# A change to a kernel

A Trainium2 kernel in Tile. Each change is traced through the code before it is run; then its result is given, and at the end why.

## The inputs

From the reference program:

~~~python
D_MODEL = 2048
BATCH = 1
SEQ = 256
DEPTH = 1
DEC_BATCH = 8
DEC_SEQ = 8
PAST_LEN = 2048
PAGE_SIZE = 128
D_SSM = D_MODEL // 2
SSM_GROUP = 16
N_SSM_GROUPS = D_SSM // SSM_GROUP
SSM_STATE = 64
D_CONV = D_MODEL // 2
CONV_WIDTH = 31
D_IN_PROJ = D_SSM + 2 * D_CONV + 2 * D_MODEL
N_EXPERT_GROUPS = 4
EXPERTS_PER_GROUP = 8
N_EXPERTS = N_EXPERT_GROUPS * EXPERTS_PER_GROUP
TOP_K_IN_GROUP = 2
D_EXPERT = D_MODEL // 8
ALPHA = (2 * DEPTH) ** 0.25
BETA = (8 * DEPTH) ** -0.25
LN_EPS = 1e-5
ADA_CHUNKS = 6
kernel_name = "gated_s5_conformer_hmoe_decoder_step"
_first_inputs = setup_inputs
_narrow_inputs = setup_inputs
~~~

The reference program's inputs, by name, type and shape:

~~~text
x_prompt: float32 [1, 256, 2048]
x_sample: float32 [8, 8, 2048]
c_prompt: float32 [1, 2048]
c_sample: float32 [8, 2048]
state_ssm_re: float32 [1, 8, 64, 64]
state_ssm_im: float32 [1, 8, 64, 64]
state_conv: float32 [1, 8, 30, 1024]
w_ada: float32 [1, 2048, 12288]
b_ada: float32 [1, 12288]
w_in: float32 [1, 2048, 7168]
ssm_a_re: float32 [1, 64, 64]
ssm_a_im: float32 [1, 64, 64]
ssm_log_dt: float32 [1, 64]
ssm_b_re: float32 [1, 64, 64, 16]
ssm_b_im: float32 [1, 64, 64, 16]
ssm_c_re: float32 [1, 64, 16, 64]
ssm_c_im: float32 [1, 64, 16, 64]
ssm_d: float32 [1, 1024]
w_s5_val: float32 [1, 1024, 2048]
w_s5_gate: float32 [1, 1024, 2048]
conv_w: float32 [1, 31, 1024]
conv_b: float32 [1, 1024]
conv_ln_g: float32 [1, 1024]
conv_ln_b: float32 [1, 1024]
w_conv_pw: float32 [1, 1024, 2048]
w_out: float32 [1, 2048, 2048]
ln1_g: float32 [1, 2048]
ln1_b: float32 [1, 2048]
moe_w_group: float32 [1, 2048, 4]
moe_b_group: float32 [1, 4]
moe_w_router: float32 [1, 2048, 32]
moe_b_router: float32 [1, 32]
moe_w_up: float32 [1, 32, 2048, 256]
moe_w_gate: float32 [1, 32, 2048, 256]
moe_w_down: float32 [1, 32, 256, 2048]
ln2_g: float32 [1, 2048]
ln2_b: float32 [1, 2048]
~~~

## The kernel

This version passes the check below. Parts that the changes do not touch are left out, as marked.

~~~python
import contextlib
import itertools
import math
import numpy as np
import concourse.bass as bass
import concourse.tile as tile
from concourse import mybir
F32 = mybir.dt.float32
F32R = mybir.dt.float32r
BF = mybir.dt.bfloat16
I32 = mybir.dt.int32
AF = mybir.ActivationFunctionType
# ... lines 13 to 16 left out
D = 2048
KT = D // 128
# ... lines 19 to 21 left out
T = SEQ + NB * TS
# ... lines 23 to 36 left out
TOK = ((0, 128), (128, 128), (256, 64))
# ... lines 38 to 83 left out
C_ID, C_TAU, C_N = 0, 128, 192
# ... lines 85 to 122 left out
def bc(ap, shape):
    return ap.to_broadcast(shape)
def build(tc, A, O):
    nc = tc.nc
    V, S, GP, PE, SY = nc.vector, nc.scalar, nc.gpsimd, nc.tensor, nc.sync
# ... lines 128 to 137 left out
    _, pp = pool(name="pp", bufs=1, space=PSUM)
    _, p0 = pool(name="p0", bufs=1)
    cmr1, pr1 = pool(name="pr1", bufs=1, side="right")
    cmr2, pr2 = pool(name="pr2", bufs=1, side="right")
    cma, pa = pool(name="pa", bufs=1)
    def acc():
        return pp.tile([128, 512], F32, name="acc", tag="acc", bufs=4)
    def s5p(name="s5p"):
        return pp.tile([128, 512], F32, name=name, tag="s5p", bufs=2)
    def tpp(name="tpp"):
        return pp.tile([128, 512], F32, name=name, tag="tpp", bufs=1)
    def stg(name="stg", shape=(128, T), dt=F32):
        return pa.tile(list(shape), dt, name=name, tag="stg", bufs=7)
    def mm(out, l, r, a, b, skip=True):
        return PE.matmul(out, lhsT=l, rhs=r, start=a, stop=b, skip_group_check=skip)
# ... lines 153 to 155 left out
    S.dma_start(out=kc, in_=A["kc"])
    ident = kc[:, C_ID:C_ID + 128]
# ... lines 158 to 160 left out
    ada = p0.tile([128, 96, NS], F32, name="ada", tag="ada")
    scT = p0.tile([128, KT, 32], F32, name="scT", tag="scT")
    bT = p0.tile([128, 96], F32, name="bT", tag="bT")
    vT = p0.tile([128, 64], F32, name="vT")
    pair = p0.tile([128, 512], F32, name="pair", tag="g2")[:, 0:64]
    pv_ = ident.rearrange("p (a h s) -> p a h s", a=2, h=2)
# ... lines 167 to 178 left out
    w_in = A["w_in"][0].rearrange("(k p) m -> p k m", p=128)
# ... lines 180 to 184 left out
        return pa.tile([128, 1024], F32, name="raw", tag="raw", bufs=4)
# ... lines 186 to 188 left out
    xt = [pr2.tile([128, D], F32, name=f"xt{i}", tag=("Wa", "Wb", "S")[i]) for i in range(3)]
    def x_load():
        for i, (t0, n) in enumerate(TOK):
            if i < 2:
                SY.dma_start(out=xt[i], in_=A["x_prompt"][0, t0:t0 + n])
            else:
                SY.dma_start(out=xt[i][:n], in_=A["x_sample"].rearrange("b s d -> (b s) d"))
    GP.memset(scT, 0.0)
    S.activation(cN[:, 0:128], cN[:, 0:128], AF.Silu)
    S.activation(cN[:KT, 128:256], cN[:KT, 128:256], AF.Silu)
    ps = tpp()
    PE.transpose(ps[:, 0:128], cN[:, 0:128], ident)
    PE.transpose(ps[:, 128:144], cN[:KT, 128:256], ident[:KT, :KT])
    V.tensor_copy(scT[:, :, 1:NS].rearrange("p k b -> p b k"), ps[:, 0:128].rearrange("p (b k) -> p b k", b=NB))
    V.tensor_copy(scT[:, :, 0], ps[:, 128:144])
    def bias_rows():
        bn = stg("bn")
        S.dma_start(out=bn[:96, :128], in_=A["b_ada"][0].rearrange("(k p) -> k p", p=128))
        ps = tpp()
        PE.transpose(ps[:, :96], bn[:96, :128], ident[:96, :96])
        V.tensor_copy(bT, ps[:, :96])
        for part in (1, 4):
            V.tensor_scalar(bT[:, 16 * part:16 * part + 16], bT[:, 16 * part:16 * part + 16], 1.0, None, op0=OP.add)
    def four(ops):
        lead = mm(*ops[0])
        with tc.issue_after(lead.ins), tc.high_priority(offset=3000):
            for x in ops[1:]:
                mm(*x)
    rawu = pa.tile([128, 2560], F32, name="rawu", tag="U")
    more = [rawu[:, 1024 * i:1024 * i + 1024] for i in range(2)]
    more.append(pa.tile([128, 1024], F32, name="rawc", tag="ct"))
    begun = itertools.count()
    turn = []
    def in_turn(o, i):
        with tc.issue_after(turn[0]) if turn else contextlib.nullcontext():
            turn[:] = [SY.dma_start(out=o, in_=i).ins]
    def ada_load(cols, k):
        i = next(begun) % 8
        raw = more[i // 2] if i % 2 and i < 7 and len(more) else raw_tile()
        if cols[1] == cols[0] + 512:
            in_turn(raw, w_ada[:, k, cols[0]:cols[0] + 1024])
        else:
            for a, c in enumerate(cols):
                in_turn(raw[:, 512 * a:512 * a + 512], w_ada[:, k, c:c + 512])
        return raw
    def ada_set(cols):
        ps = pp.tile([128, 512], F32, name="adp", tag="adp", bufs=1)
        for k in range(0, KT, 2):
            raws = [ada_load(cols, k + h) for h in range(2)]
            four([(ps[64 * a + 32 * h:64 * a + 32 * h + 32, :], scT[:, k + h, :], raws[h][:, 512 * a:512 * a + 512],
                   k == 0, k == KT - 2) for h, a in ((1, 1), (0, 0), (0, 1), (1, 0))])
            yield
            yield
        es = [stg("ae")[:, :256] for i in range(2)]
        for i, e in enumerate(es):
            S.copy(e, ps[:, 256 * i:256 * i + 256])
        yield
        tp = tpp()
        for i in range(4):
            mm(tp[:, 64 * i:64 * i + 64], es[i // 2][:, 128 * (i % 2):128 * (i % 2) + 128], pair, True, True)
        tv = tp[:, :256].rearrange("p (i a s) -> p a i s", i=4, a=2)
        for a, c in enumerate(cols):
            f = c // 128
            tt(ada[:, f:f + 4, :], tv[:, a, :, :NS], bc(bT[:, f:f + 4, None], [128, 4, NS]), op=OP.add)
        yield
    def rstd_(v, tmp, y):
        ts(v, v, EPS, None, op0=OP.add)
        root = S.activation(tmp, v, AF.Sqrt)
        V.reciprocal(y, tmp)
        tt(tmp, y, y, op=OP.mult)
        tt(tmp, tmp, v, op=OP.mult)
        ts(tmp, tmp, -0.5, 1.5, op0=OP.mult, op1=OP.add)
        tt(y, y, tmp, op=OP.mult)
        return root
    xnT = [pr2.tile([128, 8, T], F32, name=f"xnT{h}", tag=("Y0", "Y1")[h]) for h in range(2)]
    sdb = p0.tile([128, T], F32, name="sdb", tag="sdb")
    def ln0():
        st = stg("st")
        mv = stg("mv")
        for i, (t0, n) in enumerate(TOK):
            for c in range(4):
                V.bn_stats(st[:n, 24 * i + 6 * c:24 * i + 6 * c + 6], xt[i][:n, 512 * c:512 * c + 512])
            V.bn_aggr(mv[:n, 2 * i:2 * i + 2], st[:n, 24 * i:24 * i + 24].rearrange("p (c s) -> p c s", s=6))
            rstd_(mv[:n, 2 * i + 1:2 * i + 2], mv[:n, 16 + i:17 + i], mv[:n, 8 + i:9 + i])
# ... lines 273 to 278 stand in the diff
            for i, (t0, n) in enumerate(TOK):
# ... lines 280 to 290 stand in the diff
        ts(out[:, :SEQ], src[:, :SEQ], gain[:, 0:1], shift[:, 0:1], op0=OP.mult, op1=OP.add)
        o, s = (a[:, SEQ:T].rearrange("p (b t) -> p b t", b=NB) for a in (out, src))
        tt(o, s, bc(gain[:, 1:NS, None], [128, NB, TS]), op=OP.mult)
        tt(o, o, bc(shift[:, 1:NS, None], [128, NB, TS]), op=OP.add)
    def make_h(k):
        h = stg("h")[:, :T]
        modulate(h, xnT[k // 8][:, k % 8, :], ada[:, 16 + k, :], ada[:, k, :])
        S.copy(h_hi[:, k, :], h)
        tt(h_lo[:, k, :], h, h_hi[:, k, :].bitcast(F32), op=OP.subtract)
    cst = {}
    def exp_(out, x, a, b, c):
        ts(x, x, -87.0, 88.0, op0=OP.max, op1=OP.min)
        ts(a, x, 1.4426950408889634, 12582912.0, op0=OP.mult, op1=OP.add)
        ts(a, a, 12582912.0, None, op0=OP.subtract)
        stt(b, a, -0.693145751953125, x, op0=OP.mult, op1=OP.add)
        stt(b, a, -1.42860682030941723e-6, b, op0=OP.mult, op1=OP.add)
        ts(a, a, 127.0, 8388608.0, op0=OP.add, op1=OP.mult)
        V.tensor_copy(c, a)
        ts(out, b, 1.0 / 5040, None, op0=OP.mult)
        for f in (720, 120, 24, 6, 2, 1):
            stt(out, out, 1.0 / f, b, op0=OP.add, op1=OP.mult)
        ts(out, out, 1.0, None, op0=OP.add)
        tt(out, out, c.bitcast(F32), op=OP.mult)
    def s5_setup():
        misc = pa.tile([128, 1280], F32, name="misc", tag="us")
        pr, vn, h0s = misc[:, 0:130], misc[:, 256:384], misc[:, 512:1024]
        GP.dma_start(out=pr[0:32, :128], in_=A["ssm_a_re"][0].rearrange("(q h) p -> q (h p)", h=2))
        GP.dma_start(out=pr[32:64, :128], in_=A["ssm_a_im"][0].rearrange("(q h) p -> q (h p)", h=2))
        GP.dma_start(out=pr[64:96, 128:130], in_=A["ssm_log_dt"][0].rearrange("(q h) -> q h", h=2))
        V.tensor_copy(pr[64:96, :128].rearrange("q (h p) -> q h p", h=2), bc(pr[64:96, 128:130, None], [32, 2, 64]))
        ps = tpp()
        PE.transpose(ps[:, :96], pr[:96, :128], ident[:96, :96])
        are, aim, ldt = sp[:, 0, :], sp[:, 1, :], sp[:, 2, :]
        V.tensor_copy(sp[:, 0:3, :], ps[:, :96].rearrange("p (a q) -> p a q", a=3))
        w = pa.tile([128, 16, 32], F32, name="w5", tag="mk")
        w = [w[:, i, :] for i in range(16)]
        wi = w[10].bitcast(I32)
        dt_, mag, phi, cm, sm, kre, kim = w[0], sp[:, 3, :], w[1], sp[:, 4, :], sp[:, 5, :], sp[:, 6, :], sp[:, 7, :]
        exp_(dt_, ldt, w[2], w[3], wi)
        tt(w[4], dt_, are, op=OP.mult)
        exp_(mag, w[4], w[2], w[3], wi)
        tt(phi, dt_, aim, op=OP.mult)
        yield 5000
        ph = w[11].bitcast(F32R)
        V.tensor_copy(ph, phi)
        tt(w[5], phi, ph.bitcast(F32), op=OP.subtract)
        cos = pr1.tile([128, NQ, 64], F32, name="cos", tag="ta")
        sin = pr1.tile([128, NQ, 64], F32, name="sin", tag="tb")
        a = pr2.tile([128, NQ, 64], F32, name="ta_", tag="Wa")
        b = pr2.tile([128, NQ, 64], F32, name="tb_", tag="Wb")
        n = pr2.tile([128, NQ, 64], F32, name="tn_", tag="S")
        tb = bc(tau[:, None, :], [128, NQ, 64])
        tt(a, bc(ph.bitcast(F32)[:, :, None], [128, NQ, 64]), tb, op=OP.mult)
        yield 2400
        tt(b, bc(w[5][:, :, None], [128, NQ, 64]), tb, op=OP.mult)
        yield 2200
        tt(n, a, b, op=OP.add)
        yield 2200
        ts(n, n, 1.0 / (2 * math.pi), 12582912.0, op0=OP.mult, op1=OP.add)
        ts(n, n, 12582912.0, None, op0=OP.subtract)
        yield 2600
        c1 = 6.28125
        c2 = float(np.float32(np.round((2 * math.pi - c1) * 2 ** 20) / 2 ** 20))
        c3 = 2 * math.pi - c1 - c2
        for c in (c1, c2, c3):
            stt(a, n, -c, a, op0=OP.mult, op1=OP.add)
            yield 2200
        tt(a, a, b, op=OP.add)
        yield 2200
        ts(a, a, 3.1415925, -3.1415925, op0=OP.min, op1=OP.max)
        S.activation(sin, a, AF.Sin)
        yield 1300
        stt(n, a, -1.0, a, op0=OP.mult, op1=OP.max)
        ts(n, n, -1.0, math.pi / 2, op0=OP.mult, op1=OP.add)
        S.activation(cos, n, AF.Sin)
        yield 3500
        cst["cos"], cst["sin"] = cos, sin
        tt(cm, mag, cos[:, :, 63], op=OP.mult)
        tt(sm, mag, sin[:, :, 63], op=OP.mult)
        abr, abi, den, t1 = w[4], w[5], w[6], w[7]
# ... lines 371 to 373 left out
        tt(den, are, are, op=OP.mult)
# ... lines 375 to 377 left out
        tt(kre, abr, are, op=OP.mult)
# ... lines 379 to 381 left out
        tt(kim, abi, are, op=OP.mult)
# ... lines 383 to 391 left out
        kr, ki = (bc(x[:, None, :, None], [128, 2, NQ, 16]) for x in (kre, kim))
# ... lines 393 to 406 left out
        for f2 in range(4):
            ps = tpp()
            for i in range(4):
                PE.transpose(ps[:, 128 * i:128 * i + 128], pad[:, 2 * f2 + i // 2, i % 2, :], ident)
            bh, bl = (pr2.tile([128, 512], F32R, name=n, tag="pd", bufs=2) for n in ("bh", "bl"))
            S.copy(bh, ps)
# ... lines 413 to 425 left out
        for r in range(2):
            for f4 in range(2):
                ps = tpp()
                for i in range(4):
                    PE.transpose(ps[:, 128 * i:128 * i + 128], cN[:, r, 4 * f4 + i].rearrange("p d k -> p (d k)"), ident)
# ... lines 431 to 440 left out
        ps = tpp()
        PE.transpose(ps[:, :64], vn[:64, :128], ident[:64, :64])
# ... lines 443 to 447 left out
            v = A[nm][0].rearrange("b (q h) p -> (b q) (h p)", h=2)
            for i in range(2):
                GP.dma_start(out=h0s[:, 256 * r + 128 * i:256 * r + 128 * i + 128], in_=v[128 * i:128 * i + 128])
        yield 0
        ps = tpp()
        for i in range(4):
            PE.transpose(ps[:, 128 * i:128 * i + 128], h0s[:, 128 * i:128 * i + 128], ident)
        V.tensor_copy(h0.rearrange("p r b q -> p (r b q)"), ps)
        yield 500
    def split(raw_ap, n):
        hi = pa.tile([128, 1024], F32R, name="whi", tag="whi", bufs=2)
        lo = pa.tile([128, 1024], F32R, name="wlo", tag="wlo", bufs=2)
        with tc.high_priority(offset=100):
            S.copy(hi[:, :n], raw_ap)
            tt(lo[:, :n], raw_ap, hi[:, :n].bitcast(F32), op=OP.subtract)
        return hi, lo
    def mm3(ps, hi, lo, xh, xl, first, last):
        mm(ps, hi, xh, first, False)
        mm(ps, hi, xl, False, False)
        mm(ps, lo, xh, False, last)
    def gemm(wv, c0, nk, xh, xl, evac):
        pss = []
        def load(k0):
            raw = raw_tile()
            SY.dma_start(out=raw.rearrange("p (k m) -> p k m", k=4), in_=wv[:, k0:k0 + 4, c0:c0 + 256])
            return split(raw, 1024)
        def prod(k0, hi, lo):
            if not pss:
                pss.extend(acc() for _ in range(2))
            for k4 in range(4):
                k = k0 + k4
                for m in range(2):
                    c = 256 * k4 + 128 * m
                    mm3(pss[m][:, :T], hi[:, c:c + 128], lo[:, c:c + 128], xh(k), xl(k), k == 0, k == nk - 1)
            if k == nk - 1:
                for m in range(2):
                    evac(c0 // 128 + m, pss[m][:, :T])
        for k0 in range(0, nk, 4):
            yield load, prod, k0
    class Side:
        def __init__(self, *g):
            self.g, self.debt = list(g), 0.0
        def give(self, ns):
            self.debt += ns
            while self.g and self.debt > 0:
                c = next(self.g[0], None)
                if c is None:
                    self.g.pop(0)
                else:
                    self.debt -= c
            if not self.g:
                self.debt = 0.0
        def flush(self):
            self.give(1e12)
    hh = (lambda k: h_hi[:, k, :]), (lambda k: h_lo[:, k, :])
    first = [acc() for _ in range(4)] + [s5p() for _ in range(2)]
    def k_outer(k):
        make_h(k)
        raw = raw_tile()
        SY.dma_start(out=raw[:, :768], in_=w_in[:, k, 0:768])
        hi, lo = split(raw[:, :768], 768)
        for m in range(6):
            mm3(first[m][:, :T], hi[:, 128 * m:128 * m + 128], lo[:, 128 * m:128 * m + 128],
                hh[0](k), hh[1](k), k == 0, k == KT - 1)
    cwn = pa.tile([32, DS], F32, name="cwn", tag="whi", bufs=2)
    GP.dma_start(out=cwn[:CW], in_=A["conv_w"][0])
    def taps():
        ps = tpp()
        pick = ident[:CW, 0:32].rearrange("p (r s) -> p s r", s=4)
        for c in range(8):
            for j in range(4):
                x = 32 * c + 8 * j
                for s in range(4):
                    mm(ps[32 * s:32 * s + 32, x:x + 8], cwn[:CW, 128 * c + 32 * j:128 * c + 32 * j + 32], pick[:, s, :],
                       True, True)
        V.tensor_copy(cwS.rearrange("p c j r -> p (c j r)"), ps[:, :256])
        V.tensor_reduce(oneh, ident.rearrange("p (a c) -> p c a", a=4), axis=AX, op=OP.add)
    setup, norm = Side(s5_setup()), ln0()
    for q in range(4):
        for i, _ in enumerate(ada_set([D + 512 * q, 512 * q])):
# ... lines 528 to 542 stand in the diff
    for k in range(12, 16):
        k_outer(k)
    setup.flush()
    def ev_us(j, ps):
        uf = stg("uf")[:, :T]
        uh, ul = stg("uh", (128, T), F32R), stg("ul", (128, T), F32R)
        S.copy(uf, ps)
        S.dma_start(out=us_d[j], in_=uf)
        S.copy(uh, ps)
        tt(ul, ps, uh.bitcast(F32), op=OP.subtract)
        for x, part in enumerate((uh, ul)):
            sp_ = GP.dma_start(out=u_d[x, j], in_=part)
        if j == 7:
            with tc.issue_after(sp_.ins):
                for h in range(2):
                    GP.dma_start(out=xT_d[8 * h:8 * h + 8].rearrange("k p t -> p k t"), in_=xnT[h])
                GP.dma_start(out=O["conv_s"][0, :, 0:CW - 1 - TS], in_=A["state_conv"][0, :, TS:CW - 1])
    for m in range(6):
        ev_us(m, first[m][:, :T])
    uca, pds, later = {}, {}, []
    sc = A["state_conv"][0].rearrange("(i b) t c -> (b t) i c", i=2)
    def ev_ua(j, ps):
        c = j - 8
        uca[c] = stg("uca")
        S.copy(uca[c][:, :T], ps)
        pd = pds[c] = pr2.tile([128, PW], F32, name="pd", tag="pd", bufs=2)
        GP.dma_start(out=pd[:4 * (CW - 1), 32:288].rearrange("p (i c) -> p i c", i=2), in_=sc[:, :, 128 * c:128 * c + 128])
    def ev_ub(j, ps):
        c = j - 16
        s = stg("ucb")
        S.activation(s[:, :T], ps, AF.Sigmoid)
        a, pd = uca.pop(c), pds.pop(c)
        tt(a[:, :T], a[:, :T], s[:, :T], op=OP.mult)
        def tail():
            ps_ = pd[:, PS:PS + NB * PB].rearrange("p (b t) -> p b t", b=NB)
            tp = tpp()
            for i in range(2):
                PE.transpose(tp[:, 120 * i:120 * i + 120], pd[:120, 32 + 128 * i:160 + 128 * i], ident[:120, :120])
            S.copy(ps_[:, :, 0:CW - 1], tp[:, :240].rearrange("p (b t) -> p b t", b=NB))
            S.copy(ps_[:, :, CW - 1:], a[:, SEQ:T].rearrange("p (b t) -> p b t", b=NB))
            S.copy(pd[:, CW - 1:PS], a[:, :SEQ])
            GP.memset(pd[:, 0:CW - 1], 0.0)
            GP.memset(pd[:, PW - 2:], 0.0)
            GP.dma_start(out=up_d[c], in_=pd)
            tp = tpp()
            PE.transpose(tp[:94, :128], a[:, 226:320], ident)
            e = stg("uce")
            V.tensor_copy(e[:94, :128], tp[:94, :128])
            GP.dma_start(out=e_d[:, 128 * c:128 * c + 128], in_=e[:94, :128])
        later.append(tail)
    def ev_g(j, ps):
        s = stg("gt")
        S.activation(s[:, :T], ps, AF.Sigmoid)
        S.dma_start(out=gt_d[j - 24], in_=s[:, :T])
    y_hl = {}
    spare = {}
    def s5():
        cos, sin, Cl, h0 = (cst[k] for k in ("cos", "sin", "Cl", "h0"))
        mag, cm, sm = sp[:, 3, :], sp[:, 4, :], sp[:, 5, :]
        fp = p0.tile([128, 2, NQ], F32, name="fp")
        def load(ft):
            Bs = pr2.tile([128, 4, 2, 128], F32R, name="Bs", tag="Bq", bufs=1)
            us = pa.tile([128, 4, T], F32R, name="us", tag="us")
            for q in range(4):
                rows = slice(32 * q, 32 * q + 32)
                GP.dma_start(out=Bs[rows].rearrange("r j x s -> r j (x s)"),
                             in_=B_d[q // 2, ft].rearrange("(j r) s -> r j s", r=32))
                GP.dma_start(out=us[rows], in_=u_d[q % 2, ft].rearrange("(j r) t -> r j t", r=32))
            return Bs, us
        stack = load(0)
        yield 8000
        spare["T"] = pr2.tile([128, 1920], F32, name="s5T", tag="T")
        spare["S"] = pr2.tile([128, 2048], F32, name="s5S", tag="S")
        tA, tB = (spare[k][:, :1280].rearrange("p (s q t) -> p s q t", s=5, q=4) for k in "TS")
        y_hl["hi"] = pr2.tile([128, 8, T], F32R, name="y_hi", tag="Y0")
        y_hl["lo"] = pr2.tile([128, 8, T], F32R, name="y_lo", tag="Y1")
        for b in range(4):
            q0 = 8 * b
            W = (pr2.tile([128, 5, 8, 64], F32, name="Wre", tag="Wa"),
                 pr2.tile([128, 5, 8, 64], F32, name="Wim", tag="Wb"))
            mk = pa.tile([128, 8, 64], F32, name="mk", tag="mk")
            V.tensor_copy(mk, bc(mag[:, q0:q0 + 8, None], [128, 8, 64]))
            V.memset(mk[:, :, 0:1], 0.0)
            yield 1600
            def tab(x, w, qs):
                if w == 0:
                    return bc(x[:, None, qs, :], [128, 4, 4, 64])
                return bc(x[:, qs, None, 0:TS], [128, 4, NB, TS])
# ... lines 631 to 634 left out
            for f in range(2):
                ft = 2 * b + f
                Bs, us = stack
                for j in range(4):
                    for r in range(2):
                        ps = s5p()
                        mm(ps[:, :T], Bs[:, j, r, :], us[:, j, :], True, True)
                        S.copy(W[r][:, :, 4 * f + j, :], ps[:, :T].rearrange("p (s t) -> p s t", s=5))
# ... lines 643 to 678 left out
            for r in range(2):
                ws = W[r][:, 4].rearrange("p q (s t) -> p q s t", s=NB)
                tv = t3[:, r, :64].rearrange("p (q s) -> p q s", q=8)
                tt(tv, bc(mag[:, q0:q0 + 8, None], [128, 8, NB]),
# ... lines 683 to 687 left out
            for f in range(2):
# ... lines 689 to 702 left out
                py = tpp("py")
# ... lines 704 to 714 left out
                S.copy(y_hl["hi"][:, ft, :], yg[:, :T])
                tt(y_hl["lo"][:, ft, :], yg[:, :T], y_hl["hi"][:, ft, :].bitcast(F32), op=OP.subtract)
                yield 900
        for r, (np_, ns_) in enumerate((("re_p", "re_s"), ("im_p", "im_s"))):
            tp = tpp()
            e = stg("fe")
            PE.transpose(tp[:32, :128], fp[:, r, :], ident)
            V.tensor_copy(e[:32, :128], tp[:32, :128])
            GP.dma_start(out=O[np_][0, 0].rearrange("(q h) p -> q (h p)", h=2), in_=e[:32, :128])
            for i in range(2):
                tp = tpp()
                PE.transpose(tp[:, :128], h0[:, r, 4 * i:4 * i + 4, :].rearrange("p b q -> p (b q)"), ident)
# ... lines 727 to 734 left out
    def conv():
        for c in range(8):
            gt(wide, bc(cwS[:, c, :, :, None], [128, 4, 8, 32]), bc(oneh[:, None, None, :], [128, 4, 8, 32]), op=OP.mult)
            for t0, n, o0, m in ((0, CW - 3 + SEQ, 0, SEQ), (PS, NB * PB - 2, SEQ, NB * TS)):
                xs = [spare[k][:, 1280 + 304 * i:1584 + 304 * i] for k in "TS" for i in range(2)]
                for j, x in enumerate(xs):
                    v = up_d[c, 32 * j:32 * j + 32, t0:t0 + n]
                    GP.dma_start(out=x[:, :n], in_=bass.AP(v.tensor, v.offset, [[1, 4]] + list(v.ap)))
                yield 3500
                ps, lead = s5p("cv"), None
# ... lines 745 to 756 left out
    def conv_norm():
# ... lines 758 to 760 left out
        ps = s5p()
# ... lines 762 to 766 left out
        ps = s5p()
# ... lines 768 to 772 left out
            mm(ps[:, :T], ones, sq, c == 0, c == 7)
        yield 1500
        va, tm = stg("cva")[:, :T], stg("ctm")[:, :T]
        rs = wide.rearrange("p j r x -> p (j r x)")[:, :T]
        ts(va, ps[:, :T], 1.0 / DS, None, op0=OP.mult)
        rstd_(va, tm, rs)
        yield 4500
        for c in range(8):
            v = vf[:, c, :]
            tt(v, v, rs, op=OP.mult)
            S.activation(v, v, AF.Silu, bias=vT[:, 24 + c:25 + c], scale=vT[:, 16 + c:17 + c])
            yield 450
    def conv_out():
        v_ = pa.tile([128, 2, 8, T], F32R, name="vhl", tag="H1")
        vv["hi"], vv["lo"] = v_[:, 0], v_[:, 1]
        for c in range(8):
            S.copy(vv["hi"][:, c, :], vf[:, c, :])
            tt(vv["lo"][:, c, :], vf[:, c, :], vv["hi"][:, c, :].bitcast(F32), op=OP.subtract)
            yield 450
    ahead, due = [], []
    def run_main(gens, sides=(), extra=None, before=None):
        def last():
            if ahead:
                prod, k0, hl, fn, sd, ev = ahead.pop()
                if fn:
                    fn()
                due.extend(later)
                later.clear()
                prod(k0, *hl)
                while due:
                    due.pop(0)()
                for x, ns in sd:
                    x.give(ns)
                if ev:
                    ev.give(1.0)
        for g in gens:
            for load, prod, k0 in g:
                hl = load(k0)
                last()
                ahead.append((prod, k0, hl, before, sides, extra))
                before = None
        if not gens:
            last()
    def chain(*gs):
        for g in gs:
            yield from g
    g2 = []
    def ada_g2():
        psg = pp.tile([128, 512], F32, name="adp", tag="adp", bufs=1)
        for k in range(KT + 1):
            raws = []
            for i in range(2):
                raw, c = raw_tile(), 5 * D + 1024 * i
                if k < KT:
                    in_turn(raw, w_ada[:, k, c:c + 1024])
                else:
                    in_turn(raw[0:1], A["b_ada"][0:1, c:c + 1024])
                raws.append(raw)
            r = slice(0, 128 if k < KT else 1)
            four([(psg[32 * j:32 * j + 32, :], scT[:, k, :] if k < KT else ones[0:1, 0:32],
                   raws[j // 2][r, 512 * (j % 2):512 * (j % 2) + 512], k == 0, k == KT) for j in (3, 0, 1, 2)])
            if k < KT:
                yield
                yield
        g2.extend(p0.tile([128, 512], F32R, name="g2hl", tag=t) for t in ("g2", "scT"))
        for b in range(4):
            x, r, o = g2[b % 2], slice(32 * b, 32 * b + 32), 32 * (b + 1 - 2 * (b % 2))
            S.copy(x[r], psg[r])
            tt(x[o:o + 32], psg[r], x[r].bitcast(F32), op=OP.subtract)
        yield
    PACE = dict(s5=2100, conv=1900)
    def steps(g, cost):
        for _ in g:
            yield cost
    ada_rest = Side(steps(chain(*[ada_set([p * D + 1024 * i, p * D + 1024 * i + 512])
                                  for p in (2, 4, 3) for i in range(2)]), 1.3))
    g2s = ada_g2()
    ada_last = Side(steps(g2s, 2.4))
    def g2_step(n):
        for _ in range(n):
            next(g2s, None)
    side, cside = Side(), Side()
    SD = [(side, PACE["s5"]), (cside, PACE["conv"])]
    run_main([gemm(w_in, 768, KT, *hh, ev_us)])
    for i in range(4):
        run_main([gemm(w_in, 1024 + 256 * i, KT, *hh, ev_ua), gemm(w_in, 2048 + 256 * i, KT, *hh, ev_ub)], SD, ada_rest,
                 (lambda: side.g.append(s5())) if i == 0 else None)
    more.clear()
    run_main([gemm(w_in, 3072 + 256 * i, KT, *hh, ev_g) for i in range(16)], SD, ada_rest,
             lambda: cside.g.extend((conv(), conv_norm())))
    m = pa.tile([128, KT, T], F32, name="m", tag="H0")
    m_hi, m_lo = [], []
    vh = (lambda k: vv["hi"][:, k, :]), (lambda k: vv["lo"][:, k, :])
    def ev_pw(j, ps):
        gc = stg("gc")[:, :T]
        GP.dma_start(out=gc, in_=gt_d[16 + j])
        tt(m[:, j, :], gc, ps, op=OP.mult)
    def flush_conv():
        cside.flush()
        cside.g.append(conv_out())
        cside.flush()
    run_main([gemm(w_pw, 256 * i, 8, *vh, ev_pw) for i in range(8)], SD, ada_rest, flush_conv)
    yy = (lambda k: y_hl["hi"][:, k, :]), (lambda k: y_hl["lo"][:, k, :])
    val = {}
    def ev_val(j, ps):
        val[j] = stg("val")
        S.copy(val[j][:, :T], ps)
    def ev_gate(j, ps):
        if not m_lo:
            m_hi.append(pa.tile([128, KT, T], F32R, name="m_hi", tag="H1"))
            m_lo.extend(pr.tile([128, 4, T], F32R, name=f"m_lo{i}", tag=t)
                        for i, (pr, t) in enumerate(((pr1, "ta"), (pr1, "tb"), (pr1, "tc"), (pr2, "Bq"))))
        s, gs = stg("sg"), stg("gs")
        GP.dma_start(out=gs[:, :T], in_=gt_d[j])
        S.activation(s[:, :T], ps, AF.Sigmoid)
        v = val.pop(j)
        tt(s[:, :T], s[:, :T], v[:, :T], op=OP.mult)
        tt(s[:, :T], s[:, :T], gs[:, :T], op=OP.mult)
        tt(m[:, j, :], s[:, :T], m[:, j, :], op=OP.add)
        S.copy(m_hi[0][:, j, :], m[:, j, :])
        tt(m_lo[j // 4][:, j % 4, :], m[:, j, :], m_hi[0][:, j, :].bitcast(F32), op=OP.subtract)
    run_main([gemm(w, 256 * i, 8, *yy, ev) for i in range(8) for w, ev in ((w_val, ev_val), (w_gat, ev_gate))],
             SD, ada_rest, side.flush)
    r = pa.tile([128, KT, T], F32, name="r", tag="H0")
    xw = [pr2.tile([128, 512 * n], F32R, name=f"t_{t}", tag=t)
          for t, n in (("Wa", 5), ("Wb", 5), ("S", 4), ("Y0", 5), ("Y1", 5))]
    parts_of = [x[:, 512 * i:512 * i + 512] for x in xw for i in range(x.shape[1] // 512)]
    parts_of = [parts_of[6 * c:6 * c + 6] for c in range(4)]
    gTv = [x[5][:108].rearrange("p (kk f) -> p kk f", kk=4) for x in parts_of]
    kr = pa.tile([128, R_N], F32, name="kr", tag="us")
    w36 = pr2.tile([128, KT, 36], F32, name="w36", tag="pd", bufs=2)
    wg = pr2.tile([128, 1780], F32, name="wg", tag="T")
    wst = wg[:, 0:1024].rearrange("p (k c) -> p k c", k=KT)
    gp = wg[:, 1024:1600].rearrange("p (k a s) -> p k a s", k=KT, a=4)
    br, GWs = wg[0:1, 1600:1744], wg[:108, 1744:1780]
    gpx = xw[0][:, :KT * 108].rearrange("p (k c) -> p k c", k=KT)
    sums = p0.tile([128, 8], F32, name="sums")
    lg, lb = vT[:, 32:48], vT[:, 48:64]
    bal = p0.tile([128, KT], F32, name="bal")
    def prep():
        GP.dma_start(out=kr, in_=A["kr"])
        GP.dma_start(out=w36[:, :, 0:32], in_=A["moe_w_router"][0].rearrange("(k p) e -> p k e", p=128))
        GP.dma_start(out=w36[:, :, 32:36], in_=A["moe_w_group"][0].rearrange("(k p) e -> p k e", p=128))
        GP.dma_start(out=br[:, 108:140], in_=A["moe_b_router"])
        GP.dma_start(out=br[:, 140:144], in_=A["moe_b_group"])
        GP.memset(br[:, 0:108], 0.0)
        GP.memset(br[:, 27:36], 1.0)
        GP.memset(br[:, 63:72], 1.0)
        GP.memset(wst, 0.0)
        sc = stg("sc")
        bt, gb, b2, q = sc[:, 0:16], sc[:, 16:32], sc[:, 32:48], sc[:, 48:56]
        ts(bal, lb, ALPHA, None, op0=OP.mult)
        V.tensor_reduce(q[:, 0:1], lb, axis=AX, op=OP.add)
        ps = tpp()
        mm(ps[:, 0:1], ones, q[:, 0:1], True, True)
        ts(q[:, 1:2], ps[:, 0:1], 1.0 / D, None, op0=OP.mult)
        ts(bt, lb, q[:, 1:2], None, op0=OP.subtract)
        tt(gb, lg, bt, op=OP.mult)
        tt(b2, bt, bt, op=OP.mult)
        V.memset(wst[:, :, 0], 1.0)
        V.memset(wst[:, :, 32], 1.0)
        V.tensor_copy(wst[:, :, 1], lg)
        tt(wst[:, :, 2], lg, lg, op=OP.mult)
        V.tensor_copy(wst[:, :, 33], wst[:, :, 2])
        V.tensor_copy(wst[:, :, 3], gb)
        for i, x in enumerate((lg, wst[:, :, 2], gb, b2)):
            V.tensor_reduce(q[:, 4 + i:5 + i], x, axis=AX, op=OP.add)
# ... lines 940 to 942 left out
        tt(gp[:, :, 0, :], s1, bc(lg[:, :, None], [128, KT, NS]), op=OP.mult)
        tt(gp[:, :, 1, :], s1, bc(bt[:, :, None], [128, KT, NS]), op=OP.mult)
# ... lines 945 to 947 left out
        S.copy(gpx[:, :, 0:36], gv)
        S.copy(gpx[:, :, 36:72], gv)
        tt(gpx[:, :, 72:108], gv, gpx[:, :, 0:36].bitcast(F32), op=OP.subtract)
        gx = gpx.bitcast(F32)
        for k4 in range(4):
            ps = tpp()
            for k in range(4):
                PE.transpose(ps[:108, 128 * k:128 * k + 128], gx[:, 4 * k4 + k, :], ident)
            S.copy(gTv[k4], ps[:108].rearrange("p (f kk) -> p kk f", kk=4))
        ps = tpp()
# ... lines 958 to 962 left out
    psm = [s5p("psk"), s5p("pss")]
    kb = pa.tile([128, T], F32, name="kb", tag="mk")
    def pre_out(j):
        if j < KT:
            x = xr[j] = stg("xr")[:, :T]
            GP.dma_start(out=x, in_=xT_d[j])
            tt(x, x, sdb, op=OP.mult)
# ... lines 970 to 972 left out
    def fin_out(j):
# ... lines 974 to 980 left out
        def sums_():
            for i, (w, x) in enumerate(((wst[:, j, 0:32], rj), (wst[:, j, 32:64], sq))):
                mm(psm[1][c + 32 * i:c + 32 * i + 32, :T], w, x, j < 2, j >= KT - 2)
            ps = tpp()
            for i, (t0, n) in enumerate(TOK):
                mm(psm[2][:n, 36 * i:36 * i + 36], g[:, t0:t0 + n], w36[:, j, :], i + j == 0, False)
                PE.transpose(ps[:n, 128 * i:128 * i + 128], g[:, t0:t0 + n], ident)
            t = [x.rearrange("p (k b q) -> p b k q", k=4, b=4)[:, j % 4] for x in parts_of[j // 4]]
            pv = ps[:, :384].rearrange("p (i q k) -> p i k q", i=3, k=4)
            for i, (t0, n) in enumerate(TOK):
                S.copy(t[2 * i][:n], pv[:n, i])
            def lows():
                for i, (t0, n) in enumerate(TOK):
# ... lines 994 to 1000 left out
        tt(g[:, SEQ:T].rearrange("p (b t) -> p b t", b=NB), rj[:, SEQ:T].rearrange("p (b t) -> p b t", b=NB),
           bc(gp[:, j, 0, 1:NS, None], [128, NB, TS]), op=OP.mult)
    def shift():
# ... lines 1004 to 1006 left out
        psm.append(s5p("psl"))
# ... lines 1008 to 1012 left out
    def ev_out(j, ps):
# ... lines 1014 to 1016 left out
        tt(sm(r[:, j]), sm(ps), bc(g1[:, 1:NS, None], [128, NB, TS]), op=OP.mult)
# ... lines 1018 to 1024 left out
    def before_out():
        ada_rest.flush()
# ... lines 1027 to 1030 left out
    run_main([gemm(w_out, 256 * i, KT, *mh, ev_out) for i in range(8)], (), ada_last, before_out)
    run_main([])
# ... lines 1033 to 1035 left out
    rbp = [p0.tile([128, n], F32, name="rb", tag=t) for n, t in ((T, "sdb"), (8 * CW, "cwT"), (256, "sp"))]
# ... lines 1037 to 1040 left out
    def cut(*shape, parts=128):
        n = int(np.prod(shape))
        i = next(i for i, x in enumerate(rbp) if used[i] + n <= x.shape[1])
# ... lines 1044 to 1051 left out
    def x1(i):
        t0, n = TOK[i]
        for k4 in range(4):
            ps = acc()
            ph = slice(0, 128) if i < 2 else slice(64 * (k4 // 2), 64 * (k4 // 2) + 64)
            for k in range(4):
                o, x = ps[ph, 128 * k:128 * k + 128], r[:, 4 * k4 + k, t0:t0 + n]
                if ph.start:
                    mm(o, x, ident, True, True)
                else:
                    PE.transpose(o, x, ident)
# ... lines 1063 to 1067 left out
    def fill(d):
        for c in d:
            next(g2s if c == "g" else x1s, None)
    ke = p0.tile([128, E_N + 160], F32, name="ke", tag="ada")
    SY.dma_start(out=ke[:, :E_N], in_=A["ke"])
    by_hand = tc.manual_schedule(engines={PE.engine, S.engine})
# ... lines 1074 to 1082 left out
    for i, (t0, n) in enumerate(TOK):
        mm(pst[:n, 8 * i:8 * i + 8], sm_[:, t0:t0 + n], kr[:, R_SEL:R_SEL + 8], True, True)
# ... lines 1085 to 1124 left out
    tt(vx, bc(val[:, :, :, None], [128, 3, 4, NS]),
       bc(kr[:, R_SEQ:R_SEQ + 3 * NS].rearrange("p (i s) -> p i s", i=3)[:, :, None, :], [128, 3, 4, NS]), op=OP.mult)
# ... lines 1127 to 1133 left out
    for i, (t0, n) in enumerate(TOK):
        PE.transpose(psv[:108, t0:t0 + n], vs[:n, i, :].bitcast(F32), ident[:n, :n])
# ... lines 1136 to 1138 left out
    for i, (t0, n) in enumerate(TOK):
        pin = mm(psl[:n, 36 * i:36 * i + 36], rows[:, t0:t0 + n], GWs, False, True)
    fill("gxx")
    tt(rt[:, 0:2, :], psl[:, 0:72].rearrange("p (i e) -> p i e", i=2), bc(pcol[:, 0:2, None], [128, 2, 36]), op=OP.mult)
# ... lines 1143 to 1149 left out
    def top1(x, n):
        mx, oh, ix = cut(3, 1), cut(3, n), cut(3, 1)
        pl = bc(io[:, None, :n], [128, 3, n])
        V.tensor_reduce(mx, x, axis=AX, op=OP.max)
        tt(oh, x, bc(mx, [128, 3, n]), op=OP.is_lt)
        stt(oh, oh, 1000.0, pl, op0=OP.mult, op1=OP.add)
        V.tensor_reduce(ix, oh, axis=AX, op=OP.min)
        tt(oh, pl, bc(ix, [128, 3, n]), op=OP.is_equal)
# ... lines 1158 to 1161 left out
    tt(ge, gl, bc(gm, [128, 3, 4]), op=OP.subtract)
    S.activation(ge, ge, AF.Exp)
    el, es = cut(3, 4, 8), cut(3, 8)
    tt(el, rt[:, :, 0:32].rearrange("p i (g e) -> p i g e", g=4), bc(go[:, :, :, None], [128, 3, 4, 8]), op=OP.mult)
# ... lines 1166 to 1174 left out
    for c, o in enumerate((o1, o2)):
        tt(oh[c].rearrange("p i (g e) -> p i g e", g=4), bc(go[:, :, :, None], [128, 3, 4, 8]),
           bc(o[:, :, None, :], [128, 3, 4, 8]), op=OP.mult)
# ... lines 1178 to 1182 left out
        V.tensor_reduce(gsum, ge, axis=AX, op=OP.add)
# ... lines 1184 to 1189 left out
    pc = tpp("pc")
# ... lines 1191 to 1201 left out
    S.copy(cr, pc[:, 96:128])
    S.copy(c4[:, 0:1], pc[:32, 128:129])
    S.copy(pre, pc[:, 0:96].rearrange("p (i e) -> p i e", i=3))
# ... lines 1205 to 1208 left out
    po = tpp("po")
    mm(po[:, 192:224], bc(c4[:, 0:1], [32, 128]), ltm, True, True)
# ... lines 1211 to 1229 left out
    tt(tmp, pre, bc(offr[:, None, :], [128, 3, 32]), op=OP.add)
# ... lines 1231 to 1233 left out
        V.tensor_reduce(pos[c], tm2, axis=AX, op=OP.add)
# ... lines 1235 to 1243 left out
    def sorted_rows(h):
        ps = acc()
        for i, (t0, n) in enumerate(TOK):
            mm(ps[:108, :T], vs[:n, i, :], oht[:n, i, T * h:T * h + T], i == 0, i == 2)
        S.copy(rso[h], ps[:108, :T])
# ... lines 1249 to 1297 left out
    def prefetch():
        while free and next(load, "end") != "end":
            pass
    prefetch()
    slot, lane, grp = cut(2, 3), cut(2, 3), cut(2, 3)
    sli = cut(2, 3).bitcast(I32)
    pq = tpp("pq")
# ... lines 1305 to 1307 left out
    def lanes():
        mm(po[:, 256:288], bc(ke[:32, E_GB:E_GB + 1], [32, 128]), rkr, True, True)
        tt(tmp, pre, bc(po[:, None, 256:288], [128, 3, 32]), op=OP.add)
# ... lines 1311 to 1316 left out
        tt(grp, slot, lane, op=OP.subtract)
        ts(grp, grp, 1.0 / 32, None, op0=OP.mult)
        ts(lane, lane, 1.0, None, op0=OP.add)
    def places(q):
        c, i = divmod(q, 3)
        ts(ol[:, 32:33], ke[:, E_EI:E_EI + 1], float(TOK[i][0] + 1), None, op0=OP.add)
# ... lines 1323 to 1326 left out
    def table(q):
        n = TOK[q % 3][1]
# ... lines 1329 to 1332 left out
    for c in range(4):
        tv = [x.rearrange("p (kk f) -> p kk f", kk=4) for x in parts_of[c][:5]]
        for h in range(2):
            for kk in range(4):
# ... lines 1337 to 1340 left out
                (S.copy if (kk + h) % 2 else V.tensor_copy)(XS[:, 4 * c + kk, T * h:T * h + T], ps[:, :T])
# ... lines 1342 to 1359 left out
    iota1 = p0.tile([128, T], F32, name="iota1", tag="sdb")
# ... lines 1361 to 1382 left out
    def operands(t, xg):
        _, ng, g0, _ = TILES[t]
        for g in range(ng):
# ... lines 1386 to 1388 left out
            state[g % 2] = (V.tensor_copy if g % 2 == 0 else S.copy)(xg[:, :, 32 * g:32 * g + 32],
# ... lines 1390 to 1401 left out
        return tc.high_priority(offset=HB) if HB and ORDER.index(rk) >= HS else contextlib.nullcontext()
    def stage_a(tl, n):
        x = []
        for t in tl:
# ... lines 1406 to 1414 left out
            x.append((t, s5p("up") if ng == 2 else tpp("up"), xg))
# ... lines 1416 to 1432 left out
    def classes(tids, n, cl):
        GP.tensor_scalar(u[:n], th[:n], tids[:n], None, op0=OP.is_le)
        gt(oc[:n], u[:n, None, :32].to_broadcast([n, 4, 32]), u[:n, None, 1:].to_broadcast([n, 4, 32]), op=OP.subtract)
        ps = acc()
        mm(ps[:, :n], oc[:n].rearrange("p j c -> p (j c)"), ident[:n, :n], True, True)
        S.copy(cl[:, :n], ps[:, :n])
# ... lines 1439 to 1441 left out
    def gates(cl, gz):
# ... lines 1443 to 1446 left out
        S.copy(gz, gp)
# ... lines 1448 to 1450 left out
        j, ps = rows_of(b), acc()
# ... lines 1452 to 1454 left out
    def halves(b, zs):
        z, r = zs[b]
        S.copy(hi5[r, :], z[r, :])
# ... lines 1458 to 1527 left out
    def scale(t, pd):
        tt(z5, pd, fins[t][2], op=OP.mult)
        S.copy(hi5, z5)
        tt(lo5, z5, hi5, op=OP.subtract)
    def tile_of(rk):
        return next(t for t, x in enumerate(TILES) if x[0] == rk)
# ... lines 1534 to 1540 left out
    def stage_b(t, ps, rare=None):
# ... lines 1542 to 1571 left out
        if ng == 4:
# ... lines 1573 to 1575 left out
            for j in range(2):
                mm(pt[:, 128 * j:128 * j + 128], a[:, 128 * j:128 * j + 128], ident, True, True)
            V.tensor_copy(aT, pt.rearrange("p (j l) -> p j l", j=2))
        elif ng == 2:
# ... lines 1580 to 1585 left out
            mm(pt[:, :128], a[:, :128], ident, True, True)
# ... lines 1587 to 1615 left out
        if rare:
            pds = [s5p("pd") for nb in range(ng)]
# ... lines 1618 to 1621 left out
            for nb, pd in enumerate(pds):
                S.copy(beside(1024)[:, 512 * nb:512 * nb + 512], pd)
        elif rk in FINS:
# ... lines 1625 to 1629 left out
            pd = s5p("pd")
# ... lines 1631 to 1643 left out
        else:
# ... lines 1645 to 1652 left out
            for nb in range(ng):
                pd = s5p("pd")
# ... lines 1655 to 1657 left out
                for q in range(nq):
                    S.copy(zs[q * ng + nb][0][s0:s0 + m_], pd[m_ * q:m_ * q + m_])
# ... lines 1660 to 1665 left out
    def before_late():
        GP.tensor_copy(fx[0][:, 768:896].rearrange("p (c l) -> p c l", c=4),
                       bc(ke[:, None, E_S1:E_S1 + 32], [128, 4, 32]))
# ... lines 1669 to 1676 left out
        def row(t):
            L = late[t]
            ps = acc()
            mm(ps[:, :32], bc(tid[:, t:t + 1], [128, 128]), ident[:, :32], True, True)
            S.copy(L["row"], ps[:, :32])
# ... lines 1682 to 1702 left out
        def quarters(i):
            ps = acc()
            for k in range(4):
                for c in range(4):
                    j = 16 * i + 4 * c + k
                    mm(ps[32 * c:32 * c + 32, 128 * k:128 * k + 128], bc(cols[:, j:j + 1], [128, 32]), ident, True, True)
            S.copy(quarter(i), ps)
        def shares(i):
            for h in range(2):
                r = slice(64 * h, 64 * h + 64)
                S.copy(ls[r, 1024 * i:1024 * i + 1024], l2[i][r, 1024 * h:1024 * h + 1024])
# ... lines 1714 to 1718 left out
    def norm2():
# ... lines 1720 to 1722 left out
        def columns():
            ps = acc()
            PE.transpose(ps[:, :32], rows, ident[:32, :32])
            S.copy(cols, ps[:, :32])
        def wide(i, c):
            ps = acc()
            for k in range(4):
                j = 16 * i + 4 * c + k
                mm(ps[:, 128 * k:128 * k + 128], bc(cols[:, j:j + 1], [128, 128]), ident, True, True)
            S.copy(l2[i][:, 512 * c:512 * c + 512], ps)
        todo.append(("l", columns))
        todo.extend(("l", lambda i=i, c=c: wide(i, c)) for i in range(2) for c in range(4))
    def gather(t):
        ps = acc()
# ... lines 1737 to 1740 left out
        S.copy(late[t]["x"], ps)
# ... lines 1742 to 1749 left out
        V.tensor_reduce(out, x, axis=AX, op=OP.add)
# ... lines 1751 to 1822 left out
        ps = acc()
# ... lines 1824 to 1846 left out
    def affine(cs):
        for c in cs:
            pg, pb = acc(), acc()
            for k in range(4):
                for ps, col in ((pg, vT[:, 32 + 4 * c + k:33 + 4 * c + k]), (pb, bal[:, 4 * c + k:4 * c + k + 1])):
                    mm(ps[:, 128 * k:128 * k + 128], bc(col, [128, 128]), ident, True, True)
# ... lines 1853 to 1861 left out
    held = []
# ... lines 1863 to 1869 left out
    def rare():
        eng = (PE, V, S, GP, SY)
        with when(192, 0, eng):
            for t in RARE:
                rk = TILES[t][0]
                with when(160 + rk, TILES[t][3], eng):
# ... lines 1876 to 1880 left out
                    ps = tpp("up")
# ... lines 1882 to 1889 left out
    for n, rk in enumerate(ORDER[:-2]):
# ... lines 1891 to 1898 left out
        if n == NE - 3:
            by_hand3 = tc.manual_schedule(engines={e.engine for e in (PE, S, V, GP)})
            by_hand3.__enter__()
            S.activation(sums[:, 4:5], mv2[:, 0, 11:12], AF.Silu, scale=0.0, bias=0.0)
        for t, ps in zip(tl, stage_a(tl, 16 if rk == FINS[0] else 0 if rk in FINS else SA if len(tl) == 1 else 0)):
# ... lines 1904 to 1929 left out
_INS = ["x_prompt", "x_sample", "c_prompt", "c_sample", "state_ssm_re", "state_ssm_im", "state_conv",
        "w_ada", "b_ada", "w_in", "ssm_a_re", "ssm_a_im", "ssm_log_dt", "ssm_b_re", "ssm_b_im", "ssm_c_re",
# ... lines 1932 to 1934 left out
def kernel(**inputs):
# ... lines 1936 to 1940 left out
    A = {n[3:]: nc.dram_tensor(n, a.shape, mybir.dt.from_np(a.dtype), kind="ExternalInput").ap()
# ... lines 1942 to 1947 left out
~~~

## The check

Each version is built for the chip and then run in the instruction-level simulator with its race detector on. The run must end, and the outputs must be finite and agree with the reference within bounds. A version can fail by a data race, a semaphore race, a deadlock, NaN or inf, wrong values, a read of memory that it has not written, or a refusal by the build. The simulator fills memory that was never written with NaN and refuses most reads of bytes that still belong to an earlier tile. Tile gives a tile its slot at its first write; tiles of one tag take their slots in the order in which the code first writes them, while other ready work may be reordered; a deadlock over slots is found when the kernel is built. The race detector takes semaphore waits and drains, with what follows from them, as order. Queue order serves between TensorE's matmuls and transposes, except in the row-tile case below; on another engine it does not order a compute instruction's write after an earlier compute instruction's read, whatever the distance. It also counts as data races, when nothing orders them, two engines on one PSUM bank and 32-partition quadrant, reads included; two matmuls from different row tiles of one tiling mode into one bank and quadrant; and two Pool instructions in which different Q7 cores both read or both write the same 16 partitions, the cores being counted from each operand's start partition. A wait on an engine's compute instruction covers its earlier compute instructions. Most reads of SBUF or PSUM bytes last written under another tensor's name are refused, padding included.

## Change 1, to the kernel above

~~~diff
--- before.py
+++ after.py
@@ -273,6 +273,10 @@
             ts(xt[i][:n], xt[i][:n], mv[:n, 2 * i:2 * i + 1], mv[:n, 8 + i:9 + i], op0=OP.subtract, op1=OP.mult)
             stt(mv[:n, 24 + i:25 + i], mv[:n, 2 * i + 1:2 * i + 2], ALPHA, mv[:n, 8 + i:9 + i],
                 op0=OP.mult, op1=OP.mult)
+        ps = tpp()
+        for i, (t0, n) in enumerate(TOK):
+            mm(ps[:, t0:t0 + n], bc(mv[:n, 24 + i:25 + i], [n, 128]), ident[:n, :n], True, True)
+        V.tensor_copy(sdb, ps[:, :T])
         yield
         for k in range(KT):
             ps = s5p()
@@ -280,11 +284,6 @@
                 PE.transpose(ps[:, t0:t0 + n], xt[i][:n, 128 * k:128 * k + 128], ident[:n, :n])
             S.copy(xnT[k // 8][:, k % 8, :], ps[:, :T])
             yield
-        ps = tpp()
-        for i, (t0, n) in enumerate(TOK):
-            mm(ps[:, t0:t0 + n], bc(mv[:n, 24 + i:25 + i], [n, 128]), ident[:n, :n], True, True)
-        V.tensor_copy(sdb, ps[:, :T])
-        yield
     h_hi = pa.tile([128, KT, T], F32R, name="h_hi", tag="H0")
     h_lo = pa.tile([128, KT, T], F32R, name="h_lo", tag="H1")
     def modulate(out, src, gain, shift):
@@ -528,15 +527,17 @@
             if q == 0:
                 if i == 2:
                     x_load()
-                    taps()
                 if i == 3:
                     bias_rows()
                     next(norm)
-                if 6 <= i < 15:
-                    next(norm, None)
-                    next(norm, None)
+                if i == 8:
+                    taps()
+                if 12 <= i < 16:
+                    next(norm)
                 setup.give(800)
             else:
+                if i % 4 == 1 and i < 16 and q < 4:
+                    next(norm, None)
                 if i % 4 == 3 and i < 16:
                     k_outer(4 * q - 4 + i // 4)
                 setup.give(1100)
~~~

### Trace

1. The diff, in order.
   - Hunk 1 puts the `sdb` block (one `tpp()` tile, three `mm` of broadcast `mv[:n, 24 + i:25 + i]` against `ident`, `V.tensor_copy(sdb, ...)`) before `ln0`'s first `yield`.
   - Hunk 2 removes the same block and its `yield` from the end of `ln0`.
   - Hunk 3 moves `taps()` from i == 2 to i == 8 in q == 0. It replaces two `next(norm, None)` at 6 <= i < 15 by one `next(norm)` at 12 <= i < 16, and adds `next(norm, None)` at i = 1, 5, 9, 13 for q = 1..3. The tags concerned are tpp (1 slot), s5p (2 slots), and xt's Wa, Wb, S.

2. Are the moved `sdb` operands written in time? `stt(mv[:n, 24 + i:25 + i], ...)` stands directly above, in the loop over all three TOK entries. The outputs are columns 0-127, 128-255 and 256-319 of one 2 KiB bank, under 512 fp32. Operands lie in SBUF and the product goes to PSUM, legal for TensorE; VectorE evacuates it. `sdb` was allocated before `ln0`. This closes on the `stt` line.

3. Is `tpp`, with one slot, safe at i == 3? `bias_rows()` fills a tpp tile and evacuates it to `bT`; next the `sdb` tile is filled and evacuated to `sdb`. Each reader needs only its own tile, so one slot turns over. `taps()` at i == 8 likewise ends with `V.tensor_copy(cwS..., ps[:, :256])`. Its `cwn` comes from a DMA issued before the loop and takes a whi slot; `split` first asks for whi in `k_outer(0)`, at q = 1, after `taps()`. No trouble here.

4. Does the generator run far enough? `ada_set` yields 2 per pair over 8 pairs, then 2 more, so i runs 0..17. `ln0` now has 1 + 16 yields. Calls: one at i = 3; four at i = 12..15 (k = 0..3); four each for q = 1, 2, 3 (k = 4..7, 8..11, 12..15). That is 17, so the k = 15 body runs at q = 3, i = 13. `k_outer(4 * q - 4 + i // 4)` asks for k = 0 at q = 1, i = 3, and k = 11 at q = 3, i = 15; 12..15 follow the loop. Each `xnT` column is thus emitted before its `make_h`. No unwritten read arises from the count.

5. Which tiles share s5p now? `ln0` takes `ps = s5p()` for each k, and `def s5p` has bufs=2. The list `first = [acc() for _ in range(4)] + [s5p() for _ in range(2)]` also holds two s5p tiles. Those take slots at their first write, inside `k_outer(0)`: `mm3(first[m][:, :T], ..., k == 0, k == KT - 1)` for m = 4, 5. They remain in use until `ev_us(4, ...)` and `ev_us(5, ...)` read them after `k_outer(15)`.

6. Order of first writes under the old schedule: nine trips of two calls run all 16 transposes within q = 0, so every `ln0` s5p tile precedes `first[4]` and `first[5]`. In the new order, k = 0..3 come in q = 0 and k = 4 at q = 1, i = 1. Then `k_outer(0)` at i = 3 writes `first[4]` and `first[5]`, and at i = 5 comes the `ln0` tile for k = 5.

7. Can k = 5 obtain a slot? Both are held by `first[4]` and `first[5]`. Neither is released before `S.copy(uf, ps)` and the other reads in `ev_us`, which need the accumulation finished through k = 15. That includes `k_outer(5)`, whose `make_h(5)` reads `xnT[0][:, 5, :]`. That column is written only by `S.copy(xnT[k // 8][:, k % 8, :], ps[:, :T])`, from the very tile waiting for a slot. The circle is closed: slot, transpose 5, `xnT` column 5, `make_h(5)`, `mm3` for k = 5, `ev_us(4)`, slot.

8. Could reordering let k = 5 in first? Tiles of one tag are first written in code order, and `first[4]` and `first[5]` precede it. A spare bank would not appear either: acc 4 + s5p 2 + tpp 1 + adp 1 fills the 8 PSUM banks that the Trainium skill's PSUM page gives. The cycle holds on every schedule.

9. A further effect is that `xt` now stays live until transpose 15, while `s5_setup` tiles `ta_`, `tb_`, `tn_` want Wa, Wb, S. Those would wait longer on the same blocked transposes, which only compounds the finding.

10. Weighing: the `sdb` move, `taps()` and the call count close. The s5p cycle is certain and is met when slots are assigned, before any value is computed. The forecast is a deadlock over PSUM slots, found at build.

Verdict before the run: it deadlocks (chance of passing: 3 in 100).

### Result

The version deadlocked.

~~~text
DeadlockException: Deadlock detected!
Tile ta__265 (needed by I-268, InstTensorTensor from kernel.py::342) is waiting for a slot of tag 'Wa' of pool 'pr2' (bufs=1); all of that tag's slots are held by xt0_95.
Tile tb__266 (needed by I-409, InstTensorTensor from kernel.py::344) is waiting for a slot of tag 'Wb' of pool 'pr2' (bufs=1); all of that tag's slots are held by xt1_96.
Tile th_10781 (needed by I-10782, InstIota from kernel.py::1371) is waiting for a slot of tag 'bT' of pool 'p0' (bufs=1); all of that tag's slots are held by bT_78.
Tile mk_1776 (needed by I-1777, InstTensorCopy from kernel.py::625) is waiting for a slot of tag 'mk' (without tag= or offset=, a tile's tag is its name) of pool 'pa' (bufs=1); all of that tag's slots are held by w5_139.
Tile wide_1463 (needed by I-3141, InstTensorTensor from kernel.py::738) is waiting for a slot of tag 'ct' of pool 'pa' (bufs=1); all of that tag's slots are held by rawc_107.
Tile ke_10049 (needed by I-18325, InstDMACopy from kernel.py::1723) is waiting for a slot of tag 'ada' of pool 'p0' (bufs=1); all of that tag's slots are held by ada_76.
Tile s5p_538 (needed by I-539, InstMatmult from kernel.py::284) is waiting for a slot of tag 's5p' (without tag= or offset=, a tile's tag is its name) of pool 'pp' (bufs=2); all of that tag's slots are held by s5p_117, s5p_118.
Tile whi_1030 (needed by I-1032, InstTensorCopy from kernel.py::460) is waiting for a slot of tag 'whi' (without tag= or offset=, a tile's tag is its name) of pool 'pa' (bufs=2); all of that tag's slots are held by whi_923, whi_976.
Tile raw_1117 (needed by I-1118, InstDMACopy from kernel.py::224) is waiting for a slot of tag 'raw' (without tag= or offset=, a tile's tag is its name) of pool 'pa' (bufs=4); all of that tag's slots are held by raw_1028, raw_1064, raw_1078, raw_1093.
[cut]
~~~

## Trying a fix

Steps 5 to 7 found it: `s5p_538`, wanted by the `InstMatmult` at line 284, is the k = 5 transpose tile, and `s5p_117` and `s5p_118` are `first[4]` and `first[5]`. All sixteen transposes must precede `k_outer(0)`. The printed message is cut.

~~~diff
--- before.py
+++ after.py
@@ -533,9 +533,9 @@
                 if i == 8:
                     taps()
-                if 12 <= i < 16:
+                if 4 <= i:
                     next(norm)
                 setup.give(800)
             else:
-                if i % 4 == 1 and i < 16 and q < 4:
+                if q == 1 and i < 2:
                     next(norm, None)
                 if i % 4 == 3 and i < 16:
~~~

One call at i = 3, fourteen at i = 4 to 17 and two at q = 1 make 17, so k = 15 precedes `k_outer(0)` at q = 1, i = 3. The transposes stay spread one per step. `ta_` still waits for `xt`, but `ln0` takes its last `tpp` tile at i = 3, so nothing seen closes that circle. The earlier `sdb` and later `taps()` remain. The main risk is an ordering effect through left-out lines. Chance of passing: 88 in 100.

The patched version passed the check.

The run confirms that with all 16 transposes emitted before `first[4]` and `first[5]` the slot circle is gone; the patched version was not run on a chip. The patch cures the fault. It keeps the moves of `sdb` and `taps()`, but gives up running transposes beside `k_outer`. No run tested its two lines apart. "must precede `k_outer(0)`" is too strong: what k = 5 to 15 must avoid is a wait for the held `s5p` slots. A tile of another tag in `ln0` might serve as well, but the first writes of that tag would have to be counted too.

## Why change 1 failed

The rule comes from the check's terms: tiles of one tag get slots at first write, in code order, and the code gives `s5p` `bufs=2`. A tile that comes later in that order cannot feed the sums that hold both slots.

In the earlier passing kernel `6 <= i < 15` with two calls per trip ran all the transposes in q = 0, before the accumulators' first write.

On a chip. The build stops while the instructions are being ordered, so no program exists and nothing reaches a chip.

The trace in hindsight. Steps 5 to 7 decided it. Recounted: `ada_set` yields 18 times (i = 0..17); `ln0` has 17 yields against 1 + 4 + 12 = 17 calls in the failing version and 1 + 14 + 2 = 17 in the patched version; PSUM is 4 + 2 + 1 + 1 = 8 banks. In step 3 the last line of `taps()` is `V.tensor_reduce(oneh, ...)`, not the copy, but it does not read the tile. Step 9's `Wa` and `Wb` waits appear in the message and are a consequence: the earlier passing kernel and the patched version also emit `ta_` (about i = 6) before the later `xt` transposes, and both pass. The deciding steps rest on printed lines.

To carry over. When producer steps are spread out among consumers that keep long-lived accumulators, count the slots of every tag they share, in first-write order: a producer tile that comes after the accumulators fill the tag, yet feeds them, deadlocks.
